# A change to a kernel

A Trainium2 kernel in raw Bass. Each change is traced through the code before it is run; then its result is given, and at the end why.

## The inputs

From the reference program:

~~~python
D_MODEL = 1024
BATCH = 1
SEQ = 512
DEPTH = 2
CHUNK = 64
Q_BLOCK = 128
N_MIXERS = 2
N_A = (DEPTH + 1) // 2
N_B = DEPTH // 2
MLA_HEADS = 8
MLA_NOPE = 128
MLA_ROPE = 64
MLA_V = 128
MLA_Q_RANK = 384
MLA_KV_RANK = 256
MLA_IN = MLA_Q_RANK + MLA_KV_RANK + MLA_ROPE
ROPE_THETA = 10000.0
DIFF_HEADS = 8
DIFF_HEAD_DIM = 64
DIFF_V = 2 * DIFF_HEAD_DIM
DIFF_IN = 3 * DIFF_HEADS * 2 * DIFF_HEAD_DIM
D_FF = -(-8 * D_MODEL // (3 * 256)) * 256
ALPHA = (2 * DEPTH) ** 0.25
BETA = (8 * DEPTH) ** -0.25
LN_EPS = 1e-5
RMS_EPS = 1e-6
NEG_BIG = -1e30
N_EVEN = (DEPTH + 1) // 2
N_ODD = DEPTH // 2
D_A = D_MODEL // 2
A_CONV = 3
D_B = D_MODEL // 2
POOL_WINDOWS = (2, 4, 8, 16)
POOL_GROUPS = len(POOL_WINDOWS)
POOL_GC = D_B // POOL_GROUPS
EV_IN = 3 * D_A + D_B
EV_MIX = D_A + D_B
D_C = D_MODEL // 2
HEAD_DIM = 64
H_C = D_C // HEAD_DIM
D_D = D_MODEL // 2
D_CONV = 31
OD_IN = 3 * D_C + H_C + 2 * D_D
OD_MIX = D_C + D_D
D_FF_2 = int(math.ceil((8 * D_MODEL / 3) / 256) * 256)
def setup_inputs(seed=0):
    out = dict(first_inputs(seed))
    for name, value in second_inputs(seed + 1).items():
        if name != "x":
            out[name + "_2"] = value
    return out
def setup_inputs(seed=0):
    import zlib
    import numpy as np
    out = dict(_drawn_inputs(seed))
    spreads = {}
    factors = {'mla_g_q': 8.0,
     'mla_g_kv': 8.0,
     'diff_lam_k1': 8.0,
     'diff_lam_q2': 8.0,
     'diff_g_sub': 23.6,
     'od_forget_b_2': 39.016,
     'od_dw_b_2': 8.0,
     'od_cn_g_2': 6.058,
     'od_cn_b_2': 8.0,
     'ev_pool_scale_2': 3.378}
    for name, (base, spread) in spreads.items():
        noise = np.random.default_rng([zlib.crc32(name.encode()), seed]).standard_normal(out[name].shape)
        drawn = base * np.exp(spread * noise) if base else spread * noise
        out[name] = __import__('jax').numpy.asarray(drawn.astype(out[name].dtype))
    for name, factor in factors.items():
        out[name] = (out[name] * factor).astype(out[name].dtype)
    return out
~~~

## The kernel

This version passes the check below. Parts that the changes do not touch are left out, as marked.

~~~python
import itertools
import math
from contextlib import ExitStack
import concourse.bass as bass
import numpy as np
from concourse import mybir
F32 = mybir.dt.float32
F32R = mybir.dt.float32r
ALU = mybir.AluOpType
ACT = mybir.ActivationFunctionType
P = 128
S = 512
NB = S // P
D = 1024
KD = D // P
# ... lines 16 to 21 left out
RING = 6144
HALF = 512
# ... lines 24 to 49 stand in the diff
RCOL = {"cos": 0, "sin": S, "mask": 2 * S}
OUT = (2048,) * 4
# ... lines 52 to 133 left out
for _u, (_name, _i, _size, _off, _over) in enumerate(UNITS):
# ... lines 135 to 161 left out
def build(nc, x, xT, par, con, rcon, gb, w, out):
    ctx = ExitStack()
    with ctx:
        def sb(name, shape, dt=F32, stack=ctx):
            return stack.enter_context(nc.sbuf_tensor(name, shape, dt))
        def sem(name):
            return ctx.enter_context(nc.semaphore(name))
        parm = sb("parm", [P, NPAR])
# ... lines 170 to 175 left out
        lam = sb("lam", [P, 8])
# ... lines 177 to 180 left out
        sb("pad0", [P, PADDING[0]])
# ... lines 182 to 184 left out
        idle = ExitStack()
        CL = sb("CL", [P, 5, S], F32R, idle)
        mVT = [sb(f"mVT{m}", [P, S], F32, idle) for m in range(2)]
        idle.close()
        X = sb("X", [P, NB, D])
        idle = ExitStack()
# ... lines 191 to 196 stand in the diff
        dVS = sb("dVS", [P, NB, S], F32, idle)
        idle.close()
        GB = sb("GB", [P, 2 * D])
        XH = sb("XH", [P, KD, S], F32R)
        XL = sb("XL", [P, KD, S], F32R)
        idle = ExitStack()
        BS = sb("BS", [P, 2048], F32, idle)
        idle.close()
# ... lines 205 to 207 left out
        cons = sb("cons", [P, NCON])
# ... lines 209 to 213 left out
        relay = sb("relay", [1, 1])
        sb("pad1", [P, PADDING[1]])
# ... lines 216 to 221 stand in the diff
        idle = ExitStack()
        HH = sb("HH", [P, REST, S], F32R, idle)
        HL = sb("HL", [P, REST, S], F32R, idle)
        idle.close()
# ... lines 226 to 232 left out
        ph.close()
# ... lines 234 to 237 left out
        def attention_buffers(ph, tag, maps, y, pt=1):
# ... lines 239 to 245 left out
        ph = ExitStack()
# ... lines 247 to 263 left out
        ph = ExitStack()
# ... lines 265 to 275 left out
        ph = ExitStack()
# ... lines 277 to 281 left out
        idle = ExitStack()
        ect = sb("ect", [P, NB, 2 * P], F32, idle)
        ezt = sb("ezt", [P, NB, 2 * P], F32, idle)
        idle.close()
# ... lines 286 to 289 left out
        ph.close()
        ph = ExitStack()
        lf_stack = ExitStack()
        lfz, lfa, lfe, lfu, lfl, lfs, lfc, lf0 = (sb(f"lf{n}", [8, S], F32, lf_stack) for n in "zaeulsc0")
        lf_stack.close()
        fL = [[sb(f"fL{i}{m}", [P, S], F32, ph) for m in range(2)] for i in range(2)]
        fPT = [sb("fPT0", [P, NB, S], F32, ph), fPT1]
        idle = ExitStack()
        sgt = sb("sgt", [P, NB, 2 * P], F32, idle)
# ... lines 299 to 325 stand in the diff
        fB = [sq, fB1]
        fBD = [[b[:].rearrange("p (k q) -> p k q", q=P) for b in pair] for pair in ((shift, fBD0), (sqt, fBD1))]
        gate_rows = nc.dram_tensor("gate_rows", (8, S), F32, kind="Internal").ap()
        ph.close()
        bank = [ctx.enter_context(nc.psum_tensor(f"bank{i}", [P, S], F32)) for i in range(8)]
# ... lines 331 to 380 left out
        first_lo = sem("first_lo")
        x_split = sem("x_split")
# ... lines 383 to 394 stand in the diff
        rows_kept = sem("rows_kept")
        cn_ready = sem("cn_ready")
# ... lines 397 to 415 left out
        def _(sp):
# ... lines 417 to 422 left out
            sp.dma_start(parm[:], par).then_inc(par_in, 16)
            sp.dma_start(cons[:], con).then_inc(par_in, 16)
# ... lines 425 to 455 left out
        def _(act):
            unit, tiles, srcs, auxf, gates, small = (Count() for _ in range(6))
            def split_w(n=1):
                for _ in range(n):
                    name, i, size, off, overlaps = UNITS[unit.n]
                    arrivals = unit.n // SEMS + (1 if unit.n % SEMS else 0)
                    act.wait_ge(raw_ready[unit.n % SEMS], 16 * arrivals)
                    if overlaps >= 0:
                        act.wait_ge(w_used, overlaps + 1)
                    act.copy(whi[:, off:off + size], raw[:, off:off + size]).then_inc(hi_ready, 1)
                    unit.add()
            def split_block(q):
# ... lines 468 to 470 left out
                if q % 7 in SUMS:
                    act.wait_ge(bsum_ready, sums_to(q))
                    act.copy(whi[:, off:off + size], BS[:]).then_inc(bsum_hi, 1)
                else:
                    act.wait_ge(raw_ready[unit.n % SEMS], 16 * (unit.n // SEMS + (1 if unit.n % SEMS else 0)))
                    act.copy(whi[:, off:off + size], raw[:, off:off + size]).then_inc(bsum_hi, 1)
                unit.add()
            def split_x(dst, src):
                act.wait_ge(src_ready, srcs.at(1))
                act.copy(dst, src).then_inc(act_hi, 1)
                srcs.add()
            def split_at(dst, src, sem_, value):
                act.wait_ge(sem_, value)
                act.copy(dst, src).then_inc(act_hi, 1)
# ... lines 485 to 496 left out
            def split_left(q):
# ... lines 498 to 500 left out
                act.copy(AH[q % 2][:], left(q)).then_inc(asum_hi, 1)
            def ffn(last=False):
# ... lines 503 to 508 left out
                for n in range(2, FFN_UNITS - 1):
# ... lines 510 to 518 left out
                    if n < DOWN_AT and FFN_ORDER[n][0] == "gu":
# ... lines 520 to 528 left out
                        if j >= 2 * CHUNK:
                            act.wait_ge(tile_free, tiles.at())
                            act.copy(HH[:, j - 2 * CHUNK, :], sil[i][:]).then_inc(act_hi, 1)
                            lows.add()
                        if j == 2:
                            for e in range(2):
                                earlies.add()
                                act.wait_ge(et_done, earlies.at())
                                act.copy(HF[0][:, e, :], bank[4 + e][:]).then_inc(eh_ready, 1)
# ... lines 538 to 546 left out
            act.activation(lam[:, 4:6], bank[4][:, 0:2], ACT.Exp).then_inc(small_act, 1)
# ... lines 548 to 559 left out
            def exp_row(row, negcol, sumcol, out=None):
                rows_.add()
                act.wait_ge(lg_free, rows_.at())
                act.activation(row if out is None else out, row, ACT.Exp, bias=negcol, scale=-1.0, accum_out=sumcol).then_inc(exp_done, 1)
# ... lines 564 to 566 left out
            def scale_row(row, col):
                act.activation(row, row, ACT.Copy, scale=col).then_inc(p_ready, 1)
                probs.add()
            def keep_p(pt, b, qb):
# ... lines 571 to 573 left out
                act.copy(pt[:, 0:qb + 1, qb * P:n], bank[b][:, 0:n].rearrange("p (k q) -> p k q", q=P)).then_inc(tr_free, 1)
            split_w()
            tiles.add(7)
            def mla_high(p):
                for m in range(2):
                    vax.add()
                    act.wait_ge(va_done, vax.at())
                    act.copy(XH[:, 2 * p + m, :], bank[6 + m][:]).then_inc(oh_ready, 1)
# ... lines 582 to 608 left out
            def distances(h):
                slope = CCOL["slopes"] + h
                act.activation(dB[h % 2][:], dist, ACT.Copy, scale=cons[:, slope:slope + 1]).then_inc(db_ready, 1)
            def high_head(h):
                vax.add()
                act.wait_ge(va_done, vax.at())
                act.activation(YH[:, h, :], bank[7][:], ACT.Copy, scale=gsub[:]).then_inc(oh_ready, 1)
# ... lines 616 to 647 left out
            for t in range(NB):
                act.wait_ge(tile_done, tiles.at(t + 1))
                act.copy(ect[:, t, :], bank[t][:, 0:2 * P]).then_inc(ec_ready, 1)
# ... lines 651 to 662 left out
            lows.add(12)
            split_w(3)
# ... lines 665 to 684 stand in the diff
                act.activation(sgt[:, t, :], bank[t][:, 2 * P:4 * P], ACT.Sigmoid).then_inc(gate_done, 1)
# ... lines 686 to 697 stand in the diff
            act.activation(lfa[:], lfz[:], ACT.Abs).then_inc(small_act, 1)
            small.add()
# ... lines 700 to 702 left out
            act.activation(lfe[:], lfa[:], ACT.Exp, scale=-1.0).then_inc(small_act, 1)
            act.wait_ge(small_dve, 2)
            act.activation(lfl[:], lfu[:], ACT.Ln).then_inc(small_act, 1)
# ... lines 706 to 712 stand in the diff
                ins.then_inc(conv_kept, 1)
            def keep_rows(t):
                act.wait_ge(to_rows, t + 1)
                act.copy(fz[t][:, 0:S], bank[3][:]).then_inc(rows_kept, 1)
            def keep_cols(c):
                act.wait_ge(to_cols, c + 1)
                act.copy(fC[:, c, :], bank[3][:]).then_inc(cols_kept, 1)
            def gate_biases(p):
                for m in range(2):
# ... lines 722 to 739 stand in the diff
                act.wait_ge(va_done, vax.at())
                act.copy((fYH if k < 2 else XH)[:, k, :], bank[6][:]).then_inc(oh_ready, 1)
            for s in range(17):
                p, qb = divmod(s, 4)
                if s < 16:
# ... lines 745 to 751 left out
                        scale_row(fL[s % 2][m][:, 0:n], rinv[:, c + m:c + m + 1])
                    if qb == 0:
# ... lines 754 to 777 stand in the diff
                if qb == 1 and p < 3 or s in (12, 14):
                    split_w()
# ... lines 780 to 792 left out
        def _(pool):
            unit, his, whis = Count(), Count(), Count()
            def split_w(n=1):
                for _ in range(n):
                    name, i, size, off, overlaps = UNITS[unit.n]
                    pool.wait_ge(hi_ready, whis.at(1))
                    pool.tensor_tensor(wlo[:, off:off + size], raw[:, off:off + size],
                                       whi[:, off:off + size].bitcast(F32), ALU.subtract).then_inc(lo_ready, 1)
                    unit.add()
                    whis.add()
# ... lines 803 to 806 left out
            def split_x(dst, src, hi):
                pool.wait_ge(act_hi, his.at(1))
                pool.tensor_tensor(dst, src, hi.bitcast(F32), ALU.subtract).then_inc(act_lo, 1)
# ... lines 810 to 821 left out
            def split_left(q):
                pool.wait_ge(asum_hi, q + 1)
                pool.tensor_tensor(AL[q % 2][:], left(q), AH[q % 2][:].bitcast(F32), ALU.subtract).then_inc(asum_lo, 1)
# ... lines 825 to 887 left out
            split_w(3)
            layer_norm()
# ... lines 890 to 903 stand in the diff
            split_w()
            inverse_root()
# ... lines 906 to 915 left out
        def _(pe):
            unit, tiles, los, aux, accs, norms, ins_, roots, probs, lgs, trs, vas = (Count() for _ in range(12))
            freed = {}
# ... lines 919 to 933 left out
            def claim(b):
                if b in freed:
                    pe.wait_ge(*freed[b])
# ... lines 937 to 1085 left out
            def early_units(b0=4, behind=1):
                def part(t, i, off):
                    rows, out, ks = slice(t * P, (t + 1) * P), bank[b0 + t][:], range(4 * i, 4 * i + 4)
# ... lines 1089 to 1091 left out
                    for k in ks:
                        cols = slice(off + k % 4 * HALF, off + k % 4 * HALF + HALF)
# ... lines 1094 to 1096 left out
                    for k in ks:
                        cols = slice(off + k % 4 * HALF, off + k % 4 * HALF + HALF)
# ... lines 1099 to 1168 left out
            def strassen(q):
                off, i = begin_unit(), q % 2
                pe.wait_ge(asum_lo, q + 1)
                for r in range(2):
                    b, rows = 4 + 2 * i + r, slice(r * P, (r + 1) * P)
                    claim(b)
                    for k in range(4):
                        cols = slice(off + k * HALF, off + (k + 1) * HALF)
# ... lines 1177 to 1236 left out
            pe.matmul(bank[4][:, 0:2], ones[:], lam[:, 0:2], start=True, stop=True).then_inc(small_pe, 1)
# ... lines 1238 to 1321 left out
            def diff_attend(h):
                pe.wait_ge(tr_free, trs.n)
                claim(7)
                v, cols = (dVS, slice(h * P, (h + 1) * P)) if h < 4 else (dV[h % 2], slice(0, P))
# ... lines 1326 to 1404 left out
            for i in range(4):
                pe.wait_ge(act_lo, los.at(i + 1))
                claim(i)
# ... lines 1408 to 1413 left out
            for ks in OUT_KS:
# ... lines 1415 to 1427 stand in the diff
                for c in range(4):
                    ins = pe.transpose(bank[3][:, c * P:(c + 1) * P], fC[:, c, t * P:(t + 1) * P], ident)
                ins.then_inc(to_rows, 1)
                freed[3] = (rows_kept, t + 1)
            def cols_of(c):
                pe.wait_ge(rows_scaled, NB)
                claim(3)
                for t in range(NB):
                    ins = pe.transpose(bank[3][:, t * P:(t + 1) * P], fz[t][:, c * P:(c + 1) * P], ident)
                ins.then_inc(to_cols, 1)
                freed[3] = (cols_kept, c + 1)
            def odd_attend(p):
                pe.wait_ge(tr_free, trs.n)
                claim(6)
                for kb in range(NB):
                    for m in range(2):
                        half = slice(64 * m, 64 * m + 64)
                        ins = pe.matmul(bank[6][half, kb * P:S], fV[p % 2][:, kb, half], fPT[m][:, kb, kb * P:S],
                                        start=kb == 0, stop=kb == NB - 1)
# ... lines 1447 to 1458 stand in the diff
                if k == 3:
                    pe.wait_ge(tile_free, gated)
# ... lines 1461 to 1473 stand in the diff
                return (fYH[:, k, :], fYL[:, k, :]) if k < 2 else attended(k)
            def odd_out(k):
                place = (ODD_SETS[0] + ODD_SETS[1]).index(k) % 4
                out_k(off, place, *mixed_odd(k), out_ready[k], k == 0, k == 3)
            for s in range(16):
# ... lines 1479 to 1483 left out
                claim(4)
                claim(5)
                for m in range(2):
                    half = slice(64 * m, 64 * m + 64)
# ... lines 1488 to 1492 left out
                if p < 3:
                    pair_steps(off, ODD_SLOTS[2 * qb])
                    if qb == 3:
# ... lines 1496 to 1505 stand in the diff
                    pair_steps(off, ODD_SLOTS[2 * qb + 1])
                if s == 14:
# ... lines 1508 to 1517 stand in the diff
            odd_out(2)
            odd_attend(3)
# ... lines 1520 to 1522 left out
        def _(dve):
# ... lines 1524 to 1529 left out
            def take(op, n=1):
                dve.wait_ge(tile_done, tiles.at(n))
                op().then_inc(tile_free, n)
                tiles.add(n)
# ... lines 1534 to 1562 left out
            def low_half(t, d, banks):
                dve.wait_ge(xh_ready, 8 * norms.n + 2 * t + d + 1)
                cols = slice(t * P, (t + 1) * P)
                dve.tensor_tensor(XL[:, 4 * d:4 * d + 4, cols], bank[banks[(2 * t + d) % 4]][:].rearrange("p (k q) -> p k q", q=P),
                                  XH[:, 4 * d:4 * d + 4, cols].bitcast(F32), ALU.subtract).then_inc(xl_ready, 1)
            def token_norm(b0, tbanks, scale):
# ... lines 1569 to 1572 left out
                for t in range(NB):
# ... lines 1574 to 1582 left out
                    for d in range(2):
                        dve.scalar_tensor_tensor(xhalf(t, d), xhalf(t, d), moment[:, t, 0:1], GB[:, d * HALF:(d + 1) * HALF],
                                                 ALU.subtract, ALU.mult).then_inc(step, 1)
                        steps.add()
                    dve.wait_ge(troot_ready, 4 * norms.n + t + 1)
                    for d in range(2):
                        dve.wait_ge(step, steps.at(d - 1))
                        dve.scalar_tensor_tensor(xhalf(t, d), xhalf(t, d), troot[:, t:t + 1], GB[:, D + d * HALF:D + (d + 1) * HALF],
                                                 ALU.mult, ALU.add).then_inc(xn_ready, 1)
# ... lines 1592 to 1600 left out
            def block_sum(q):
# ... lines 1602 to 1607 left out
                dve.tensor_tensor(BS[:], raw[:, own:own + 2048], raw[:, prev:prev + 2048],
                                  ALU.add if PRODUCTS[q % 7][4] > 0 else ALU.subtract).then_inc(bsum_ready, 1)
            def low_block(q):
# ... lines 1611 to 1613 left out
                dve.tensor_tensor(wlo[:, off:off + 2048], src, whi[:, off:off + 2048].bitcast(F32), ALU.subtract).then_inc(bsum_lo, 1)
            def left_sum(q):
                first, second, sign = PRODUCTS[q % 7][0:3]
                c = q // 7 % 2
                if sign:
# ... lines 1619 to 1622 left out
                    dve.tensor_tensor(AS[:], corner(c, *first), corner(c, *second),
                                      ALU.add if sign > 0 else ALU.subtract).then_inc(asum_ready, 1)
# ... lines 1625 to 1692 left out
            def normalise(A, i, qb, col):
# ... lines 1694 to 1698 left out
                dve.tensor_scalar(row, row, A["rinv"][:, col:col + 1], None, ALU.mult).then_inc(p_ready, 1)
# ... lines 1700 to 1705 left out
            for k in range(KD):
                dve.wait_ge(first_in[k], 32)
                link(dve.tensor_copy(XH[:, k, :], xs[:, k, :]))
                dve.tensor_tensor(XL[:, k, :], xs[:, k, :], XH[:, k, :].bitcast(F32), ALU.subtract).then_inc(x_split, 1)
            dve.wait_ge(raw_ready[1], 16)
            link(dve.tensor_copy(whi[:, 3072:6144], raw[:, 3072:6144]))
            dve.tensor_tensor(wlo[:, 3072:6144], raw[:, 3072:6144], whi[:, 3072:6144].bitcast(F32),
                              ALU.subtract).then_inc(dve_split, 1)
            dve.wait_ge(par_in, 48)
            dve.tensor_tensor(lam[:, 0:2], parm[:, PCOL["lam"]:PCOL["lam"] + 4:2], parm[:, PCOL["lam"] + 1:PCOL["lam"] + 4:2],
                              ALU.mult).then_inc(small_dve, 1)
            dve.tensor_scalar(gsub[:], pcol("g_sub"), 1.0 - LAMBDA_INIT, None, ALU.mult)
            cosT, sinT, maskT = (rtab[:, RCOL[n]:RCOL[n] + S] for n in ("cos", "sin", "mask"))
            def rope(dst, b):
                dve.wait_ge(tile_done, tiles.at(1))
                for q in range(4):
                    a, o = 32 * q, 32 * (q ^ 1)
                    dve.tensor_tensor(shift[o:o + 32, :], bank[b][a:a + 32, :], sinT[a:a + 32, :], ALU.mult).then_inc(step, 1)
# ... lines 1724 to 1744 left out
            def low_latents(js):
                for j in js:
                    dve.wait_ge(act_hi, (3, 4, 5, 1, 2)[j])
                    dve.tensor_tensor(CL[:, j, :], Cf[:, j, :], CH[:, j, :].bitcast(F32), ALU.subtract).then_inc(latent_lo, 1)
# ... lines 1749 to 1795 left out
            def weights_of_row(s, j):
# ... lines 1797 to 1802 left out
                dve.scalar_tensor_tensor(dL[i][0][:, 0:n], second[:, 0:n], ratio[:, i:i + 1], dL[i][0][:, 0:n],
                                         ALU.mult, ALU.add).then_inc(p_ready, 1)
                link(dve.tensor_scalar(es[:, e:e + 1], rowsum[:, c:c + 1], rowsum[:, c:c + 1], RMS_EPS, ALU.mult, ALU.mult))
            def head_squares(h):
# ... lines 1807 to 1815 left out
                dve.scalar_tensor_tensor(st[:, 2 * NB:3 * NB], tvar[:], 1.0 / P, es[:, e:e + NB], ALU.mult, ALU.add).then_inc(var_ready, 1)
# ... lines 1817 to 1862 left out
            def pool_tile(i):
# ... lines 1864 to 1873 left out
                link(dve.tensor_tensor(EP[:, i, 0:PADW], src[:, PADW:2 * PADW], cons[:, CCOL["invcnt"] + 16 * i:CCOL["invcnt"] + 16 * i + 16], ALU.mult))
                dve.tensor_tensor(EP[:, i, 0:PADW], EP[:, i, 0:PADW], eu[0][:, PADW:2 * PADW], ALU.subtract).then_inc(src_ready, 1)
# ... lines 1876 to 1890 left out
            for i in (2, 3):
# ... lines 1892 to 1894 left out
                take(lambda: dve.tensor_tensor(ez[:, 2:2 + S], bank[b + 1][:], ec[:], ALU.mult))
# ... lines 1896 to 1898 left out
            for i in range(4):
                take(lambda: dve.tensor_scalar(EY[:, 4 + i, :], bank[i][:], pcol("pool_s", i), None, ALU.mult))
            for i in range(4):
                take(lambda: dve.tensor_tensor(EY[:, i, :], bank[4 + i][:], EY[:, i, :], ALU.mult))
# ... lines 1903 to 1922 stand in the diff
                        ins = dve.scalar_tensor_tensor(acc, fz[i][:, k:k + S], wk, acc, ALU.mult, ALU.add)
                    if k < TAPS - 1:
# ... lines 1925 to 1943 stand in the diff
            dve.wait_ge(small_dve, 2)
            link(dve.scalar_tensor_tensor(lfc[:], lfu[:], 1.0, lfe[:], ALU.subtract, ALU.subtract))
            link(dve.scalar_tensor_tensor(lfc[:], lfc[:], -1.0 / HD_SCALE, lfs[:], ALU.mult, ALU.mult))
            smalls.add()
            dve.wait_ge(small_act, smalls.at())
# ... lines 1949 to 1958 stand in the diff
                dve.wait_ge(lg_done, lgs.at(1))
                lgs.add()
                first = BIG
                if qb:
                    first = partmax[:, col:col + 1]
                    link(dve.tensor_tensor_reduce(
                        out=out[:, 0:n0], in0=bank[b][:, 0:n0], in1=fB[s // 4 % 2][m][:, 0:n0], scale=-HD_SCALE, scalar=BIG,
                        op0=ALU.add, op1=ALU.min, accum_out=first))
                dve.tensor_tensor_reduce(
                    out=out[:, n0:n0 + P], in0=bank[b][:, n0:n0 + P], in1=fBD[s // 4 % 2][m][:, qb, :], scale=-HD_SCALE,
                    scalar=first, op0=ALU.add, op1=ALU.min, accum_out=negmax[:, col:col + 1]).then_inc(lg_free, 1)
            def row_stats(t):
                dve.wait_ge(rows_kept, t + 1)
# ... lines 1972 to 1978 stand in the diff
                o, c = (p + 1) % 2, 2 * (s % 2)
                if qb == 0 and p < 4:
# ... lines 1981 to 1987 left out
                if qb == 1 and p in (1, 2):
                    ohs.add()
                    dve.wait_ge(oh_ready, ohs.at())
                    take_value(lambda: dve.tensor_tensor(fYL[:, p - 1, :], bank[6][:], fYH[:, p - 1, :].bitcast(F32), ALU.subtract))
                if s in (13, 16):
                    low_value(2 if s == 13 else 3, 6)
# ... lines 1994 to 2005 stand in the diff
                    dve.wait_ge(root_ready, roots.at())
                    dve.scalar_tensor_tensor(st[:, 3 * NB:4 * NB], moment[:, :, 0], -1.0, root[:], ALU.mult, ALU.mult).then_inc(cn_ready, 1)
            assert not taps_left
# ... lines 2009 to 2011 left out
def host_layout(inp):
    f = lambda a: np.asarray(a)
    def ktiles(m):
        return m.reshape(m.shape[0] // P, P, m.shape[1]).transpose(1, 0, 2)
    def unit(m, size=None):
        u = ktiles(m).reshape(P, -1)
        return u if size is None or u.shape[1] == size else np.pad(u, ((0, 0), (0, size - u.shape[1])))
    def down(m, depths):
        starts = np.cumsum((0,) + depths)
# ... lines 2021 to 2056 left out
    cv = win[:, :, 1:3].transpose(3, 1, 0, 2, 4).reshape(4, P, 2048)
    pool = f(inp["ev_pool_w_2"])[0].transpose(1, 0, 2).reshape(P, 512)
    early = win[:, :, 1:3, 0:2].reshape(2, 4, P, HALF).transpose(0, 2, 1, 3).reshape(2, P, 2048)
    w["ev_in"] = np.concatenate([early, u, cv[2:]])
    w["ev_pool"], w["ev_b"] = pool[None], b
    m = f(inp["ev_w_out_2"])[0]
    w["ev_o"] = down(np.concatenate([m[D // 2:], m[:D // 2]]), (4, 4))
    win = f(inp["od_w_in_2"])[0]
    w["od_f"] = unit(win[:, 1536:1664])[None]
    glu = win[:, 1544:2568].reshape(KD, P, 2, 4, P).transpose(3, 1, 0, 2, 4).reshape(4, P, 2048)
    early = np.concatenate([win[:, 1544:1544 + 2 * P], win[:, 2056:2056 + 2 * P]], 1)
    w["od_early"] = early.reshape(2, 4, P, HALF).transpose(0, 2, 1, 3).reshape(2, P, 2048)
    w["od_glu"] = glu[2:]
    w["od_in"] = win[:, 0:1536].reshape(KD, P, 3, 4, P)[:, :, vqk].transpose(3, 1, 0, 2, 4).reshape(4, P, 3072)
    m = f(inp["od_w_out_2"])[0].reshape(KD, P, D)
# ... lines 2072 to 2082 stand in the diff
        for layer in range(2):
            for kind in ("ln_mix", "ln_ffn"):
                row = np.concatenate([f(inp[f"{kind}_g{tag}"])[layer], f(inp[f"{kind}_b{tag}"])[layer]])
                norms.append(np.broadcast_to(row, (P, 2 * D)))
    return w, par, np.stack(norms)
def constants():
    p = np.arange(P)[:, None]
    con = np.zeros((P, NCON), np.float32)
# ... lines 2091 to 2096 stand in the diff
        con[:, CCOL["invcnt"] + 16 * g:CCOL["invcnt"] + 16 * g + 16] = 1.0 / np.minimum(np.arange(16) + 1, win)
    con[:, CCOL["slopes"]:CCOL["slopes"] + 8] = -2.0 ** -np.arange(1, 9) / HD_SCALE
    inv = np.float32(10000.0) ** (-np.arange(0, ROPE, 2, dtype=np.float32) / np.float32(ROPE))
    ang = (np.arange(S, dtype=np.float32)[None, :] * inv[:, None].astype(np.float32)).astype(np.float32)
    cos, sin = np.cos(ang), np.sin(ang)
    rcon = np.concatenate([np.concatenate([cos] * 4), np.concatenate([sin, -sin] * 2),
                           np.where(hidden, NEG, 0.0)], 1).astype(np.float32)
    return con, rcon
def kernel(**inputs):
# ... lines 2106 to 2108 left out
    con, rcon = constants()
    x = np.asarray(inputs["x"])[0]
    arrays = {"x": x.reshape(NB, P, D), "xT": x.T.reshape(KD, P, S), "par": par, "con": con, "rcon": rcon, "gb": gb}
# ... lines 2112 to 2119 left out
~~~

## The check

Each version is built for the chip and then run in the instruction-level simulator with its race detector on. The run must end, and the outputs must be finite and agree with the reference within bounds. A version can fail by a data race, a semaphore race, a deadlock, NaN or inf, wrong values, a read of memory that it has not written, or a refusal by the build. The simulator fills memory that was never written with NaN and refuses most reads of bytes that still belong to an earlier tile.

## Change 1, to the kernel above

~~~diff
--- before.py
+++ after.py
@@ -24,26 +24,28 @@
 ALPHA = 4.0 ** 0.25
 LN_EPS, RMS_EPS = 1e-5, 1e-6
 NEG = -1e30
-GLU_BANKS = ((0, 1), (0, 1), (2, 0), (1, 2))
+GLU_BANKS = ((0, 1), (0, 1), (0, 1), (2, 3))
 BIG = 3.0e38
 MLA_SCALE = (NOPE + ROPE) ** -0.5
 HD_SCALE = 64 ** -0.5
 LAMBDA_INIT = 0.8 - 0.6 * math.exp(-0.3)
 TAPS = 31
 CONV_BANK = (7, 4, 5, 3)
-DIAGONALS = 4
+BLOCKED = 2
+TAP_BLOCKS = 8
+SPAN = 4 * (TAP_BLOCKS - 1) + S
 COUNTS = (D // 2, QR, KVR, P)
 WINDOWS = (2, 4, 8, 16)
 PADC, PADW = TAPS - 1, 16
-PADDING = (56, 136)
+PADDING = (56, 104)
 PCOL, _n = {}, 0
 for _name, _w in (("g_c", 5), ("g_sub", 1), ("conv_w", 12), ("pool_s", 4),
-                  ("dw_w", 4 * TAPS), ("dw_b", 4), ("cn_g", 4), ("cn_b", 4), ("lam", 4), ("f_b", 1)):
+                  ("dw_w", (4 - BLOCKED) * TAPS), ("dw_b", 4), ("cn_g", 4), ("cn_b", 4), ("lam", 4), ("f_b", 1), ("taps", 32 * BLOCKED)):
     PCOL[_name] = _n
     _n += _w
 NPAR = _n
 CCOL, _n = {}, 0
-for _name, _w in (("ident", P), ("dist", S), ("causal", P), ("invcnt", 64), ("slopes", 8)):
+for _name, _w in (("ident", P), ("dist", S), ("causal", P), ("invcnt", 64), ("slopes", 8), ("stack", 32)):
     CCOL[_name] = _n
     _n += _w
 NCON = _n
@@ -191,6 +193,9 @@
         fPT1 = sb("fPT1", [P, NB, S], F32, idle)
         idle.close()
         idle = ExitStack()
+        TD = [sb(f"TD{i}", [P, 32, 32], F32, idle) for i in range(BLOCKED)]
+        idle.close()
+        idle = ExitStack()
         mPT1 = sb("mPT1", [P, NB, S], F32, idle)
         idle.close()
         idle = ExitStack()
@@ -216,6 +221,9 @@
         ident = cons[:, CCOL["ident"]:CCOL["ident"] + P]
         dist = cons[:, CCOL["dist"]:CCOL["dist"] + S]
         causal = cons[:, CCOL["causal"]:CCOL["causal"] + P]
+        stack = cons[:, CCOL["stack"]:CCOL["stack"] + 32]
+        def pcol_block(name, i):
+            return parm[:, PCOL[name] + 32 * i:PCOL[name] + 32 * i + 32]
         def pcol(name, i=0):
             return parm[:, PCOL[name] + i:PCOL[name] + i + 1]
         ph = ExitStack()
@@ -299,27 +307,23 @@
         zt = sb("zt", [P, NB, 2 * P], F32, idle)
         idle.close()
         fC = sb("fC", [P, 4, S], F32, ph)
+        idle = ExitStack()
+        ZS = [sb(f"ZS{i}", [P, 4, SPAN], F32, idle) for i in range(BLOCKED)]
+        idle.close()
         fYH = sb("fYH", [P, 2, S], F32R, ph)
         fQ = [sb(f"fQ{i}", [P, S], F32, ph) for i in range(2)]
         fK = [sb(f"fK{i}", [P, S], F32, ph) for i in range(2)]
         fV = [sb(f"fV{i}", [P, NB, P], F32, ph) for i in range(2)]
         fVT = sb("fVT", [P, S], F32, ph)
-        idle = ExitStack()
-        fB1 = [sb(f"fB1{m}", [P, S], F32, idle) for m in range(2)]
-        idle.close()
-        dg = [sb(f"dg{i}", [P, 2 * P], F32R, ph) for i in range(DIAGONALS)]
+        fB1 = [sb(f"fB1{m}", [P, S], F32, ph) for m in range(2)]
         idle = ExitStack()
         fBD0 = sb("fBD0", [P, S], F32, idle)
         idle.close()
         cum = sb("cum", [8, S], F32, ph)
-        fz = [sb(f"fz{i}", [P, PADC + S], F32, ph) for i in range(4)]
+        fz = [sb(f"fz{i}", [P, PADC + S + 2], F32, ph) for i in range(4)]
         idle = ExitStack()
         fYL = sb("fYL", [P, 2, S], F32R, idle)
         idle.close()
-        fzH = sb("fzH", [P, PADC + S], F32R, ph)
-        fzL = sb("fzL", [P, PADC + S], F32R, ph)
-        cwH = sb("cwH", [P, TAPS], F32R, ph)
-        cwL = sb("cwL", [P, TAPS], F32, ph)
         partmax = sb("partmax", [P, 4], F32, ph)
         fBD1 = sb("fBD1", [P, S], F32, ph)
         fsig = sqt
@@ -383,12 +387,10 @@
         rope_ready = sem("rope_ready")
         gz_done = sem("gz_done")
         z_kept = sem("z_kept")
-        z_high = sem("z_high")
-        z_low = sem("z_low")
-        cw_hi = sem("cw_hi")
-        cw_lo = sem("cw_lo")
-        dg_ready = sem("dg_ready")
-        dg_used = sem("dg_used")
+        zs_in = [sem(f"zs_in{i}") for i in range(BLOCKED)]
+        z_padded = sem("z_padded")
+        td_ready = sem("td_ready")
+        blocks_done = sem("blocks_done")
         conv_done = sem("conv_done")
         conv_kept = sem("conv_kept")
         to_rows = sem("to_rows")
@@ -665,20 +667,17 @@
             layer_norm((0, 1, 2, 3), True)
             ffn()
             layer_norm((4, 5, 6, 7), True)
-            def diagonals(ks):
-                for k in ks:
-                    if k >= DIAGONALS:
-                        act.wait_ge(dg_used, k - DIAGONALS + 1)
-                    d = dg[k % DIAGONALS]
-                    act.activation(d[:, 0:P], ident, ACT.Copy, scale=cwH[:, k:k + 1].bitcast(F32))
-                    act.activation(d[:, P:2 * P], ident, ACT.Copy, scale=cwL[:, k:k + 1]).then_inc(dg_ready, 1)
+            def spread_taps(i):
+                act.wait_ge(z_kept, i + 1)
+                for j in range(4):
+                    for g in range(4):
+                        act.dma_start(ZS[i][32 * j:32 * j + 32, g, :], fz[i][32 * g:32 * g + 32, j:j + SPAN]).then_inc(zs_in[i], 16)
             def sigmoid(i):
                 act.wait_ge(tile_done, tiles.at(2))
                 act.wait_ge(tile_free, tiles.at())
                 act.activation(fsig[:], bank[GLU_BANKS[i][1]][:], ACT.Sigmoid).then_inc(gate_done, 1)
                 gates.add()
                 tiles.add(2)
-            act.copy(cwH[:], parm[:, PCOL["dw_w"]:PCOL["dw_w"] + 4 * TAPS:4]).then_inc(cw_hi, 1)
             split_w()
             for t in range(NB):
                 act.wait_ge(tile_done, tiles.at(t + 1))
@@ -686,12 +685,11 @@
             gates.add(NB)
             tiles.add(NB)
             split_w()
-            act.wait_ge(gz_done, 1)
-            act.copy(fz[1][:, PADC:], bank[5][:]).then_inc(z_kept, 1)
-            act.wait_ge(gz_done, 2)
-            act.copy(fzH[:, PADC:], bank[6][:]).then_inc(z_high, 1)
-            act.wait_ge(cw_lo, 1)
-            diagonals(range(0, 20))
+            act.wait_ge(z_padded, 1)
+            for e, b in ((0, 6), (1, 5)):
+                act.wait_ge(gz_done, e + 1)
+                act.copy(fz[e][:, PADC:PADC + S], bank[b][:]).then_inc(z_kept, 1)
+                spread_taps(e)
             split_w()
             tiles.add(1)
             act.wait_ge(tile_free, tiles.at())
@@ -706,7 +704,7 @@
             small.add(2)
             def keep_conv(i, sem_, value):
                 act.wait_ge(sem_, value)
-                if i == 0:
+                if i < BLOCKED:
                     ins = act.activation(fC[:, i, :], bank[CONV_BANK[i]][:], ACT.Identity, bias=pcol("dw_b", i))
                 else:
                     ins = act.copy(fC[:, i, :], bank[CONV_BANK[i]][:])
@@ -722,18 +720,16 @@
                     h = 2 * p + m
                     act.dma_start(fB[p % 2][m][:], gate_rows[h:h + 1, :].to_broadcast([P, S])).then_inc(gate_in[p % 2], 16)
             sigmoid(2)
-            diagonals(range(20, 24))
+            keep_conv(0, blocks_done, 1)
+            split_w()
             act.wait_ge(cum_ready, 1)
             act.dma_start(gate_rows, cum[:]).then_inc(rows_out, 16)
-            diagonals(range(24, TAPS))
             act.wait_ge(rows_out, 16)
             gate_biases(0)
-            keep_conv(1, conv_done, 1)
-            keep_conv(0, dg_used, TAPS)
-            split_w()
             sigmoid(3)
             split_w()
-            keep_conv(2, conv_done, 2)
+            keep_conv(1, blocks_done, 2)
+            keep_conv(2, conv_done, 1)
             tiles.add(3)
             def odd_high(k):
                 vax.add()
@@ -754,24 +750,24 @@
                         vax.add()
                 if qb == 1 and p:
                     odd_high(p - 1)
-                if s in (6, 7):
-                    keep_rows((1, 3)[s - 6])
-                if s in (9, 10):
-                    keep_cols((0, 2)[s - 9])
+                if s in (5, 6):
+                    keep_rows((1, 3)[s - 5])
+                if s in (8, 9):
+                    keep_cols((0, 2)[s - 8])
                 for m in range(2) if s else ():
                     keep_p(fPT[m], 6 + m, (s - 1) % 4)
-                if s == 5:
-                    keep_conv(3, conv_done, 3)
-                if s in (5, 6):
-                    keep_rows((0, 2)[s - 5])
-                if s == 8:
+                if s == 4:
+                    keep_conv(3, conv_done, 2)
+                if s in (4, 5):
+                    keep_rows((0, 2)[s - 4])
+                if s == 7:
                     act.wait_ge(cn_ready, 1)
                     for t in range(NB):
                         act.activation(fz[t][:, 0:S], fz[t][:, 0:S], ACT.Identity, bias=st[:, 3 * NB + t:3 * NB + t + 1],
                                        scale=root[:, t:t + 1]).then_inc(rows_scaled, 1)
-                if s in (9, 10):
-                    keep_cols((1, 3)[s - 9])
-                if s == 11:
+                if s in (8, 9):
+                    keep_cols((1, 3)[s - 8])
+                if s == 10:
                     act.wait_ge(cols_kept, 4)
                     for c in range(4):
                         act.activation(fC[:, c, :], fC[:, c, :], ACT.Silu, bias=pcol("cn_b", c), scale=pcol("cn_g", c)).then_inc(swished, 1)
@@ -890,14 +886,21 @@
             ffn()
             layer_norm()
             pool.wait_ge(xn_ready, 2 * norms.n)
-            split_w(4)
+            def tap_weights(i):
+                pool.tensor_tensor(TD[i][:], stack.unsqueeze(1).to_broadcast([P, 32, 32]),
+                                   pcol_block("taps", i).unsqueeze(2).to_broadcast([P, 32, 32]), ALU.mult).then_inc(td_ready, 1)
+            split_w(3)
+            tap_weights(0)
+            split_w()
+            tap_weights(1)
+            split_w()
             def diagonal_biases(p):
                 pool.wait_ge(gate_in[p % 2], 32 * (p // 2 + 1))
                 for m in range(2):
                     pool.tensor_tensor(fBD[p % 2][m], fB[p % 2][m][:].rearrange("p (k q) -> p k q", q=P),
                                        causal.unsqueeze(1).to_broadcast([P, NB, P]), ALU.add).then_inc(gate_ready, 1)
             diagonal_biases(0)
-            split_w(2)
+            split_w()
             diagonal_biases(1)
             split_w()
             diagonal_biases(2)
@@ -1415,13 +1418,16 @@
                 out_steps(begin_unit(), ks, mixed)
             out_units(mixed)
             ffn(True)
-            def conv_taps(ks):
-                for k in ks:
-                    pe.wait_ge(dg_ready, k + 1)
-                    d, z = dg[k % DIAGONALS], slice(k, k + S)
-                    pe.matmul(bank[7][:], d[:, 0:P], fzH[:, z], start=k == 0, stop=False)
-                    pe.matmul(bank[7][:], d[:, 0:P], fzL[:, z], start=False, stop=False)
-                    pe.matmul(bank[7][:], d[:, P:2 * P], fzH[:, z], start=False, stop=k == TAPS - 1).then_inc(dg_used, 1)
+            def conv_blocks(i):
+                b = CONV_BANK[i]
+                pe.wait_ge(td_ready, i + 1)
+                pe.wait_ge(zs_in[i], 256)
+                claim(b)
+                for k in range(TAP_BLOCKS):
+                    for g in range(4):
+                        ins = pe.matmul(bank[b][32 * g:32 * g + 32, :], TD[i][:, 4 * k + g, :], ZS[i][:, g, 4 * k:4 * k + S],
+                                        start=k == 0, stop=k == TAP_BLOCKS - 1)
+                ins.then_inc(blocks_done, 1)
             def rows_of(t):
                 pe.wait_ge(conv_kept, 4)
                 claim(3)
@@ -1447,12 +1453,12 @@
                 value_end(ins, 6)
                 out_ready[p] = (va_free, vas.n)
             def z_transposes():
-                for e, b in ((1, 5), (0, 6)):
+                for e, b in ((0, 6), (1, 5)):
                     claim(b)
                     for t in range(NB):
                         ins = pe.transpose(bank[b][:, t * P:(t + 1) * P], zt[:, t, e * P:(e + 1) * P], ident)
                     ins.then_inc(gz_done, 1)
-                freed[5], freed[6] = (z_kept, 1), (z_low, 1)
+                freed[6], freed[5] = (z_kept, 1), (z_kept, 2)
             off, gated = begin_unit(), tiles.at()
             claim(2)
             for k in range(KD):
@@ -1461,13 +1467,11 @@
                     z_transposes()
                 ins = product(bank[2][:], off + k * P, XH[:, k, :], XL[:, k, :], k == 0, k == KD - 1)
             tile_end(ins, 2)
-            pe.wait_ge(z_low, 1)
-            claim(7)
-            conv_taps(range(0, 16))
             unit_into(GLU_BANKS[2])
-            conv_taps(range(16, TAPS))
-            freed[3], freed[4], freed[5], freed[7] = ((conv_kept, n) for n in (4, 1, 3, 2))
+            conv_blocks(0)
             unit_into(GLU_BANKS[3])
+            conv_blocks(1)
+            freed[7], freed[4], freed[5], freed[3] = ((conv_kept, n + 1) for n in range(4))
             unit_into((0, 6, 7))
             out_ready = {k: (act_lo, los.at(k - 3)) for k in (4, 5, 6, 7)}
             def mixed_odd(k):
@@ -1496,10 +1500,10 @@
                         pair_steps(off, ODD_SLOTS[7])
                 elif qb:
                     odd_out((1, 5, 7)[qb - 1])
-                if s in (6, 7):
-                    rows_of((1, 3)[s - 6])
-                if s in (9, 10):
-                    cols_of((0, 2)[s - 9])
+                if s in (5, 6):
+                    rows_of((1, 3)[s - 5])
+                if s in (8, 9):
+                    cols_of((0, 2)[s - 8])
                 for m in range(2) if s else ():
                     p_transposes(6 + m, fL[(s - 1) % 2][m], (s - 1) % 4 + 1)
                 if p < 3 and qb < 3:
@@ -1508,10 +1512,10 @@
                     off = begin_unit()
                 if p == 3 and qb < 3:
                     odd_out((0, 4, 6)[qb])
-                if s in (5, 6):
-                    rows_of((0, 2)[s - 5])
-                if s in (9, 10):
-                    cols_of((1, 3)[s - 9])
+                if s in (4, 5):
+                    rows_of((0, 2)[s - 4])
+                if s in (8, 9):
+                    cols_of((1, 3)[s - 8])
             los.add(4)
             for m in range(2):
                 p_transposes(6 + m, fL[1][m], NB)
@@ -1903,20 +1907,22 @@
             los.add(KD)
             out_projection()
             ffn()
-            for z in (fzH, fzL):
-                dve.memset(z[:, 0:PADC].bitcast(F32), 0.0)
-            for z in fz[1:]:
+            for z in fz[:BLOCKED]:
+                dve.memset(z[:, 0:PADC], 0.0)
+                pad = dve.memset(z[:, PADC + S:], 0.0)
+            pad.then_inc(z_padded, 1)
+            for z in fz[BLOCKED:]:
                 dve.memset(z[:, 0:PADC], 0.0)
             def glu(i):
                 dve.wait_ge(gate_done, gates.at(1))
                 gates.add()
-                take(lambda: dve.tensor_tensor(fz[i][:, PADC:], fsig[:], bank[GLU_BANKS[i][0]][:], ALU.mult), 2)
+                take(lambda: dve.tensor_tensor(fz[i][:, PADC:PADC + S], fsig[:], bank[GLU_BANKS[i][0]][:], ALU.mult), 2)
                 dve.wait_ge(tile_free, tiles.at())
-            taps_left = [(i, k) for i in range(1, 4) for k in range(TAPS)]
+            taps_left = [(i, k) for i in range(BLOCKED, 4) for k in range(TAPS)]
             def taps(n):
                 for _ in range(n):
                     i, k = taps_left.pop(0)
-                    acc, wk = bank[CONV_BANK[i]][:], pcol("dw_w", 4 * k + i)
+                    acc, wk = bank[CONV_BANK[i]][:], pcol("dw_w", (4 - BLOCKED) * k + i - BLOCKED)
                     if k == 0:
                         ins = dve.tensor_scalar(acc, fz[i][:, 0:S], wk, pcol("dw_b", i), ALU.mult, ALU.add)
                     else:
@@ -1925,19 +1931,12 @@
                         link(ins)
                     else:
                         ins.then_inc(conv_done, 1)
-            dve.wait_ge(cw_hi, 1)
-            dve.tensor_tensor(cwL[:], parm[:, PCOL["dw_w"]:PCOL["dw_w"] + 4 * TAPS:4], cwH[:].bitcast(F32), ALU.subtract).then_inc(cw_lo, 1)
             for t in range(NB):
                 dve.wait_ge(gate_done, gates.at(t + 1))
                 take(lambda: dve.tensor_tensor(zt[:, t, :], sgt[:, t, :], bank[t][:, 0:2 * P], ALU.mult))
             gates.add(NB)
-            dve.wait_ge(z_high, 1)
-            dve.tensor_tensor(fzL[:, PADC:], bank[6][:], fzH[:, PADC:].bitcast(F32), ALU.subtract).then_inc(z_low, 1)
-            dve.wait_ge(z_kept, 1)
-            taps(3)
             take(lambda: dve.tensor_scalar(lfz[:], bank[2][0:8, :], parm[0:8, PCOL["f_b"]:PCOL["f_b"] + 1], None, ALU.add))
             link(dve.memset(lf0[:], 0.0))
-            taps(21)
             smalls.add(3)
             dve.wait_ge(small_act, smalls.at())
             dve.tensor_scalar(lfu[:], lfe[:], 1.0, None, ALU.add).then_inc(small_dve, 1)
@@ -1949,10 +1948,10 @@
             link(dve.scalar_tensor_tensor(lfz[:], lfz[:], 0.0, lfl[:], ALU.min, ALU.subtract))
             link(dve.scalar_tensor_tensor(lfz[:], lfz[:], -1.0 / HD_SCALE, lfc[:], ALU.mult, ALU.add))
             dve.tensor_tensor_scan(cum[:], lfz[:], lf0[:], 0.0, ALU.add, ALU.add).then_inc(cum_ready, 1)
-            taps(TAPS - 24)
             glu(2)
-            taps(TAPS)
+            taps(22)
             glu(3)
+            taps(TAPS - 22)
             def forget_logits(s, m, qb, col, b):
                 n0 = qb * P
                 out = fL[s % 2][m]
@@ -1972,7 +1971,7 @@
                 link(dve.bn_stats(stats[:, t, 0, :], fz[t][:, 0:S]))
                 link(dve.bn_aggr(moment[:, t, :], stats[:, t, 0:1, :]))
             for t in range(3):
-                taps((0, 2, 5)[t])
+                taps((5, 6, 6)[t])
                 copy_tile((fVT, fQ[0], fK[0])[t][:], (0, 6, 7)[t])
             for s in range(17):
                 p, qb = divmod(s, 4)
@@ -1994,12 +1993,12 @@
                 for t in finished(ODD_SLOTS[2 * qb] + ODD_SLOTS[2 * qb + 1], (KD,) * 3) if p < 3 else ():
                     copy_tile((fVT, fQ[o], fK[o])[t][:], t)
                 taps(min(5, len(taps_left)))
+                if s == 5:
+                    row_stats(0)
                 if s == 6:
-                    row_stats(0)
-                if s == 7:
                     row_stats(1)
                     row_stats(2)
-                if s == 8:
+                if s == 7:
                     row_stats(3)
                     dve.tensor_scalar(st[:, 2 * NB:3 * NB], moment[:, :, 1], LN_EPS, None, ALU.add).then_inc(var_ready, 1)
                     roots.add()
@@ -2072,11 +2071,13 @@
     w["od_o"] = down(np.concatenate([m[k] for k in ODD_SETS[0] + ODD_SETS[1]]), (4, 4))
     cols = lambda a: f(a).reshape(-1, P).T
     pad = lambda a: np.pad(f(a).reshape(-1, 1), ((0, P - f(a).size), (0, 0)))
+    dw = np.concatenate([f(inp["od_dw_w_2"]).reshape(TAPS, D // 2), np.zeros((4 * TAP_BLOCKS - TAPS, D // 2), np.float32)])
+    blocked = [dw[:, i * P:(i + 1) * P].reshape(TAP_BLOCKS, 4, 4, 32).transpose(1, 3, 0, 2).reshape(P, 32) for i in range(BLOCKED)]
     par = np.concatenate([
         cols(inp["mla_g_q"]), cols(inp["mla_g_kv"]), cols(inp["diff_g_sub"]), cols(inp["ev_conv_w_2"]),
-        cols(inp["ev_pool_scale_2"]), cols(inp["od_dw_w_2"]), cols(inp["od_dw_b_2"]), cols(inp["od_cn_g_2"]),
+        cols(inp["ev_pool_scale_2"]), cols(inp["od_dw_w_2"]).reshape(P, TAPS, 4)[:, :, BLOCKED:].reshape(P, -1), cols(inp["od_dw_b_2"]), cols(inp["od_cn_g_2"]),
         cols(inp["od_cn_b_2"]), pad(inp["diff_lam_q1"]), pad(inp["diff_lam_k1"]), pad(inp["diff_lam_q2"]),
-        pad(inp["diff_lam_k2"]), pad(inp["od_forget_b_2"])], 1)
+        pad(inp["diff_lam_k2"]), pad(inp["od_forget_b_2"])] + blocked, 1)
     assert par.shape == (P, NPAR)
     norms = []
     for tag in ("", "_2"):
@@ -2091,6 +2092,7 @@
     con[:, CCOL["ident"]:CCOL["ident"] + P] = np.eye(P)
     x = np.arange(S)[None, :]
     hidden = (x - (S - P)) // 64 > p // 64
+    con[:, CCOL["stack"]:CCOL["stack"] + 32] = p % 32 == np.arange(32)[None, :]
     con[:, CCOL["dist"]:CCOL["dist"] + S] = np.where(hidden, 1e32, np.abs(p + (S - P) - x))
     con[:, CCOL["causal"]:CCOL["causal"] + P] = np.where(np.arange(P)[None, :] > p, NEG, 0.0)
     for g, win in enumerate(WINDOWS):
~~~

### Trace

1. Hunks, in diff order.
 - Constants: GLU_BANKS becomes (0,1) three times, then (2,3). PADDING[1] goes 136 to 104. dw_w shrinks to 62 columns, "taps" adds 64, "stack" adds 32.
 - TD[0..1] (4 KiB each) is an idle allocation in front of GB. `stack` and `pcol_block` are new.
 - Odd phase: ZS is an idle allocation after fC, fB1 becomes a live tensor, and fz is 544 wide. dg, fzH, fzL, cwH and cwL are removed, and fYL stays idle.
 - Semaphores: zs_in, z_padded, td_ready and blocks_done replace seven others.
 - ACT: spread_taps DMAs, keep_conv order, rows and columns one step earlier.
 - Pool: tap_weights between splits. PE: conv_blocks into banks 7 and 4.
 - DVE: taps only for channel blocks 2 and 3. Host: tables.

2. Tables. `dw` has 32 rows, reshaped to (8,4,4,32) and transposed to [j, c, k, g], so partition 32j+c, column 4k+g holds tap 4k+j of channel 32g+c. `TD[i][:, 4 * k + g, :]` is that value on `p % 32 == c'`. ZS partition 32j+c, column q of group g holds fz[32g+c, j+q]. The product sums z[4k+j+q]*tap[4k+j], which is the convolution. The DVE taps read column 2k+i-2, and the host keeps columns 2 and 3 of each four. Both agree.

3. Bounds and bytes. SPAN = 4*7+512 = 540. The largest source slice is 3:543 in a width of 544. Columns 542 and 543 are zeroed by `dve.memset(z[:, PADC + S:], 0.0)`, and `act.wait_ge(z_padded, 1)` precedes the ACT copies and their DMAs. At k=7 the read is 28:540, inside ZS. No unwritten byte is met.

4. DMA count: 4 j times 4 g = 16 DMAs of 16 each, so `zs_in[i]` reaches 256. PE waits 256, the full total, so every transfer has landed; one semaphore per i keeps the two sets apart.

5. Accumulation flags. Four groups g are open in bank 7, each with its own start at k=0. They lie in different quadrants (32g to 32g+31). The Trainium skill's PSUM page makes the zero region the bank times the written quadrants, so the groups do not clear one another. Operands have K=128, M=32, N=512, all fp32, in one bank.

6. Banks. GLU 3 lands in 2 and 3, and block 3's taps also use bank 3. DVE runs glu(3) before any block-3 tap, and glu(3) waits gate_done from the sigmoid that read bank 3. Bank 5: ACT waits `z_kept` 2 inside spread_taps(1), then runs sigmoid(2), then DVE starts block-2 taps. conv_kept counts 1, 2, 3, 4 match the keep order 0, 1, 2, 3 and the freed line for 7, 4, 5, 3.

7. Is there a cycle? ACT waits blocks_done 1 before a split, and PE issues conv_blocks(0) before GLU 3. The pool split that moved ahead of diagonal_biases(0) matches the ACT split that moved ahead of gate_biases(0). Taps: 22+9 finish block 2, then 5+6+6 before the loop and 5, 5, 4 at s=0, 1, 2 finish block 3. conv_done is 2 before ACT's wait at s=4. rows_of and keep_rows both go 0, 1, 2, 3 over s=4, 5, 6; columns go over s=8, 9. No cycle in the printed lines.

8. ZS overlays fYH (4096), fQ (4096), fK (4096), fV (4096) and 896 bytes of fVT: 2*4*540*4 = 17280. The first DVE copies into fVT and fQ need tiles from `unit_into((0, 6, 7))`, which follows conv_blocks(1) on PE. The Trainium skill's TensorE page has matmuls complete in program order. That closes.

9. TD overlays GB and fPT1. Pool writes TD after `pool.wait_ge(xn_ready, 2 * norms.n)`. ACT writes fPT1 only from transposes that follow conv_blocks(1).

10. fYL: what now shares its bytes? It is allocated in idle, closed at once, and the next allocations reuse its place. It takes 2*512*4 = 4096 bytes. Before, fzH and fzL (2168 bytes each) lay there, dead by the time of fYL. After the change the next lines are `partmax = sb("partmax", [P, 4], F32, ph)` and `fBD1 = sb("fBD1", [P, S], F32, ph)`. So bytes 0 to 2047, fYL[:,0], hold partmax (16 bytes, perhaps rounded up) and nearly all of fBD1. fBD1's tail runs into fYL[:,1].

11. Are both live at once? `fBD` gives fBD[1] = (sqt, fBD1), used for p=1 (s=4 to 7) and p=3 (s=12 to 15). DVE writes `fYL[:, p - 1, :]` at qb==1, p=1, which is s=5, and at s=9 for p=2. At s=6, `in1=fB`'s diagonal partner `fBD[s // 4 % 2][m][:, qb, :]` with m=1 reads fBD1 columns 256 to 383, now low residuals instead of gate plus causal mask. At s=6 DVE also writes partmax over the first columns of fYL[:,0]. The overlap is a certain corruption.

12. Is the overlap ordered? Pool writes fBD1 for p=3 after `gate_in[1]` reaches 64. The existing protection must keep fB and fBD of p=1 until their logits are read (s=7), but it knows nothing of fYL. DVE's write of fYL[:,1] at s=9 covers the tail of fBD1 and waits `oh_ready`; no printed line puts it before or after the pool write. PE's `odd_out(0)` at s=12 reads fYL[:,0] after va_free, with no printed wait on gate_ready. Those pairs, on different engines, have no edge of their own. The ACT gate_biases(3) site and the pool's diagonal_biases(3) are left out, so an accidental order cannot be excluded.

13. On a chip, if they happened to be ordered, fYL[:,0] would hold mask entries of -1e30 when PE multiplies it; outputs near 1e29 would overflow when squared in the norm, giving inf. Otherwise the lost mask in one head gives wrong finite values.

14. Space: parm goes 163 to 165 columns, cons plus pad1 is unchanged, and the odd phase shrinks, so the build has room.

15. Weighing. The convolution itself closes. The removal of fzH and fzL leaves fYL on top of live partmax and fBD1, which is certain to be wrong. The race detector should meet the unordered pool, DVE and PE accesses to these bytes during the attention loop, before any output is compared; inf or wrong values are the fallback. Forecast: failure by a data race on fYL and fBD1.

Verdict before the run: it fails with a data race (chance of passing: 4 in 100).

### Result

The version read memory that it had not written, or went out of bounds.

~~~text
RuntimeError: Attempt to read data for sbuf tensor fBD1 (id: 146) accessed memory that's potentially conflicting with
  - fYL (line 168, 
~~~

## Trying a fix

Steps 10 and 11 found this fault: the message's `fBD1` (id 146) is the live mask and its `fYL` the idle tensor beneath. The text is cut at "line 168,". A repair must give `fYL` bytes that neither `partmax` nor `fBD1` shares.

~~~diff
--- before.py
+++ after.py
@@ -322,7 +322,5 @@
         cum = sb("cum", [8, S], F32, ph)
         fz = [sb(f"fz{i}", [P, PADC + S + 2], F32, ph) for i in range(4)]
-        idle = ExitStack()
-        fYL = sb("fYL", [P, 2, S], F32R, idle)
-        idle.close()
+        fYL = sb("fYL", [P, 2, S], F32R, ph)
         partmax = sb("partmax", [P, 4], F32, ph)
         fBD1 = sb("fBD1", [P, S], F32, ph)
~~~

Held on `ph`, `fYL` keeps 4096 bytes to itself, and `partmax` and `fBD1` follow it. The removed `fzH`, `fzL`, `cwH` and `cwL` freed 4584 bytes and the wider `fz` took 32, so space should suffice. `ZS` lies earlier and does not move. The remaining risk is a later fault that the stopped run hid, such as the norm moved to s=7 waiting in a cycle through left-out lines. A pass is likely. Chance of passing: 85 in 100.

The patched version passed the check.

The pass confirms that separate bytes for `fYL` cure the refused read, and that the moved norm at s=7 brought no deadlock; the patched version was not run on a chip. The patch adds no order and keeps the whole change. It gives up the overlay: `fYL` now holds 4096 bytes for the phase.

## Why change 1 failed

The deciding rule is the check's own: most reads of bytes that another tensor's write has taken are refused, this one among them. Before the change, `fzH` and `fzL` protected these lines: their 4336 bytes covered all of `fYL` and were dead once the convolution was over. On a chip the residuals would replace gate and mask values in the logits, so the code shows real harm (not run).

The trace in hindsight. Steps 10 and 11 hold and decide the case; step 15 went wrong: "The race detector should meet the unordered pool, DVE and PE accesses". Step 11 calls the overlap "a certain corruption", and both of its accesses are DVE instructions, the write at s=5 and the read likely at s=6 (the call of `forget_logits` is left out). That certain event ranks above step 12's possible race, whose dated accesses are at s=9 and s=12 (the site of the Pool write for p=3 is left out). Step 15 applied no such ranking.

The first run stopped on the refused read, so it does not show whether step 12's pairs are unordered; with `fYL` on its own bytes they are absent from the patched version. Step 13's inf is a guess about size (not run). Step 1 miscounts when it says that the new semaphores "replace seven others": the diff removes six (`z_high`, `z_low`, `cw_hi`, `cw_lo`, `dg_ready`, `dg_used`), which does not touch the verdict.

To carry over. When a change deletes, moves or resizes buffers that an immediately closed `idle` tensor was laid over, recompute which live tensors now fall on its bytes. If on every schedule one name is written and the other is then read, in an order that waits fix, whether on one engine or across engines, with no new write of the name that is read in between, and the read is of a kind that the check refuses (most are), forecast the checker's refusal of that read ahead of a possible race.
